# A change to a kernel

A Trainium2 kernel in raw Bass. Each change is traced through the code before it is run; then its result is given, and at the end why.

## The inputs

From the reference program:

~~~python
D_MODEL = 1024
BATCH = 1
SEQ = 256
DEPTH = 1
DEC_BATCH = 8
DEC_SEQ = 1
PAST_LEN = 2048
PAGE_SIZE = 128
GLA_HEADS = 4
GLA_KEY_WIDTH = D_MODEL // 2
GLA_VAL_WIDTH = D_MODEL
GLA_DK = GLA_KEY_WIDTH // GLA_HEADS
GLA_DV = GLA_VAL_WIDTH // GLA_HEADS
GLA_GATE_RANK = 16
GLA_GATE_TAU = 16.0
GLA_CHUNK = 64
RG_WIDTH = D_MODEL
RG_BLOCKS = 8
RG_BLOCK_W = RG_WIDTH // RG_BLOCKS
CONV_W = 4
RG_C = 8.0
N_BRANCH = 2
N_IN = 2 * GLA_KEY_WIDTH + 2 * GLA_VAL_WIDTH + GLA_GATE_RANK + RG_WIDTH + N_BRANCH * D_MODEL
N_EXPERTS = 32
TOP_K = 4
D_EXPERT = D_MODEL
SWIGLU_LIMIT = 7.0
SWIGLU_ALPHA = 1.702
MOE_BLOCK = 128
DEEPNORM_ALPHA = (2.0 * DEPTH) ** 0.25
DEEPNORM_BETA = (8.0 * DEPTH) ** -0.25
LN_EPS = 1e-5
kernel_name = 'gla_rglru_moe_deepnorm_step'
~~~

The reference program's inputs, by name, type and shape:

~~~text
x_prompt: float32 [1, 256, 1024]
x_sample: float32 [8, 1, 1024]
state_gla: float32 [1, 8, 4, 128, 256]
state_rglru: float32 [1, 8, 1024]
state_conv: float32 [1, 8, 3, 1024]
ln1_g: float32 [1, 1024]
ln1_b: float32 [1, 1024]
w_in: float32 [1, 1024, 6160]
gla_w_a2: float32 [1, 16, 512]
gla_b_a: float32 [1, 512]
gla_norm_g: float32 [1, 1024]
rg_conv_w: float32 [1, 4, 1024]
rg_conv_b: float32 [1, 1024]
rg_w_a: float32 [1, 8, 128, 128]
rg_b_a: float32 [1, 1024]
rg_w_x: float32 [1, 8, 128, 128]
rg_b_x: float32 [1, 1024]
rg_lambda: float32 [1, 1024]
b_merge: float32 [1, 2048]
w_branch: float32 [1, 2, 1024, 1024]
w_o: float32 [1, 1024, 1024]
ln2_g: float32 [1, 1024]
ln2_b: float32 [1, 1024]
router_w: float32 [1, 1024, 32]
router_b: float32 [1, 32]
moe_w_gu: float32 [1, 32, 1024, 2048]
moe_b_gu: float32 [1, 32, 2048]
moe_w_down: float32 [1, 32, 1024, 1024]
moe_b_down: float32 [1, 32, 1024]
~~~

## The kernel

This version passes the check below. Parts that the changes do not touch are left out, as marked.

~~~python
from contextlib import ExitStack
import concourse.bass as bass
from concourse import mybir
F32 = mybir.dt.float32
BF16 = mybir.dt.bfloat16
I32 = mybir.dt.int32
ALU = mybir.AluOpType
ACT = mybir.ActivationFunctionType
AX_X = mybir.AxisListType.X
P = 128
D = 1024
NB = D // P
SEQ, DEC = 256, 8
T = SEQ + DEC
H, DK, DV = 4, 128, 256
CH = 64
NCH = SEQ // CH
RANK = 16
CW = 4
CIN = CW - 1 + SEQ + DEC * CW
COUT = CIN - (CW - 1)
E = 32
CAP = 64
PAIRS = E // 2
PASSES = -(-T // CAP)
F = D
ALPHA = 2.0 ** 0.25
EPS = 1e-5
LIMIT, SWISH = 7.0, 1.702
TILES = [(0, P), (P, P), (2 * P, DEC)]
NT = len(TILES)
FAR = 4096.0
WCOL = 256
SLOT = NB * T
PACK = {}
# ... lines 36 to 41 left out
NPACK = _at
OUT_CONVP, OUT_CONVS, OUT_HP, OUT_HS = 0, 24, 24 + 192, 24 + 192 + 8
NOUT = OUT_HS + NB * DEC
# ... lines 45 to 58 left out
def build(nc, xT, w_in, w_branch, w_o, gla_w_a2, rg_w_a, rg_w_x, state_gla, pack, b_gu, ln1_g, ln1_b, ln2_g, ln2_b,
          router_b, w_gu, w_down, b_down, y_prompt, y_sample, gla_prompt, gla_sample, small):
    jobs = mixer_jobs()
    job = {n: i for i, n in enumerate(jobs)}
    q0, k0, v0, g0 = 0, H * DK, 2 * H * DK, 2 * H * DK + D
    low0 = g0 + D
# ... lines 65 to 67 left out
    def add_tiles(name, matrix, col, blocks):
        for b in range(0, blocks, 2):
            tiles.append((name, b, matrix, col + b * P))
# ... lines 71 to 78 left out
    add_tiles("wo", w_o[0], 0, NB)
    tile_of = {f"{n}{b + j}": (i, j) for i, (n, b, _, _) in enumerate(tiles) for j in range(2)}
    with ExitStack() as ctx:
        def sb(name, shape, dt=F32):
            return ctx.enter_context(nc.sbuf_tensor(name, shape, dt))
        def ps(name, shape):
            return ctx.enter_context(nc.psum_tensor(name, shape, F32))
        def sem(name):
            return ctx.enter_context(nc.semaphore(name))
# ... lines 88 to 93 left out
        arena = sb("arena", [P, 10 * SLOT])
        def slot(i, first=0, size=SLOT):
            return arena[:, i * SLOT + first:i * SLOT + first + size]
        def blocks(ap, n):
            return ap.rearrange("p (n t) -> p n t", n=n)
        HALF = H * T
# ... lines 100 to 107 left out
        kT = blocks(slot(8, 0, HALF), H)
        qT = blocks(slot(8, HALF, HALF), H)
        vT = blocks(slot(9), NB)
        za = blocks(slot(2, 0, HALF), H)
        zb = blocks(slot(2, HALF, HALF), H)
        bc = blocks(slot(3, 0, HALF), H)
        eb = blocks(slot(3, HALF, HALF), H)
        enb = blocks(slot(5, 0, HALF), H)
        kd = blocks(slot(5, HALF, HALF), H)
        qe = blocks(slot(4, 0, HALF), H)
        ke = blocks(slot(4, HALF, HALF), H)
        gT = blocks(slot(6), NB)
        vtok = slot(0, 0, NT * D).rearrange("p (t n) -> p t n", t=NT)
        kdt = slot(2, 0, NT * H * DK).rearrange("p (t n) -> p t n", t=NT)
        scs = slot(2, NT * H * DK, 8 * CH).rearrange("p (g t) -> p g t", t=CH)
        otok = slot(8, 0, NT * D).rearrange("p (t n) -> p t n", t=NT)
        mgla = blocks(slot(3), NB)
        mrg = blocks(slot(5), NB)
        oT = blocks(slot(4), NB)
        merged = blocks(slot(2), NB)
        yT = blocks(slot(0), NB)
        ytok = slot(8, 0, NT * D).rearrange("p (t n) -> p t n", t=NT)
        x1 = slot(5, 0, NT * D).rearrange("p (t n) -> p t n", t=NT)
        x1T = blocks(slot(4), NB)
        ln1 = slot(7, 0, 2 * D).rearrange("p (a n) -> p a n", a=2)
        ln2 = slot(3, 0, 2 * D).rearrange("p (a n) -> p a n", a=2)
        yacc = blocks(slot(4), NB)
        xg = blocks(slot(2, 0, NB * 2 * CAP), NB)
        HF = F // 2
        x_flat = x_in[:, :, :].rearrange("p n t -> p (n t)")
        eo = x_flat[:, 0:D]
        wpick = x_flat[:, D:D + NT * 2 * CAP].rearrange("p (t c) -> p t c", t=NT)
        pick = x_flat[:, D + 384:D + 384 + NT * CAP].bitcast(BF16).rearrange("p (t c) -> p t c", t=NT)
        swT = x_flat[:, D + 576:D + 576 + T]
        gbuf, ubuf, tbuf, sbuf_ = (slot(8, i * HF, HF) for i in range(4))
        act_s = slot(9, 0, HF)
        act_t = slot(2, D, HF).rearrange("p (c s) -> p c s", c=4)
        xparts = [[slot(0, (3 * t + part) * HF, HF).bitcast(BF16) for part in range(3)] for t in range(2)]
        xparts.append([slot(9, 960, HF).bitcast(BF16), slot(9, 960 + HF, HF).bitcast(BF16),
                       slot(2, D + HF, HF).bitcast(BF16)])
        b3 = slot(1, 1024, F).bitcast(BF16)[0:3 * E, :]
        braw = gu_w[0:3 * E, 4, :]
        y2 = slot(0, 0, NT * D).rearrange("p (t n) -> p t n", t=NT)
        consts = sb("consts", [P, NPACK])
        def con(name):
            a, w = PACK[name]
            return consts[:, a:a + w]
        conv_w, conv_b = blocks(con("conv_w"), NB), con("conv_b")
        router_w = blocks(con("router_w"), NB)
        ident = sb("ident", [P, P])
        before = sb("before", [P, P])
        ones = sb("ones", [P, P])
        causal = sb("causal", [P, CH])
        keep = sb("keep", [P, T])
        iota = sb("iota", [P, CAP])
        low_w = sb("low_w", [P, NB, RANK])
        a2 = sb("a2", [RANK, H * DK])
        lowT = sb("lowT", [RANK, T])
        rb = sb("rb", [P, E])
        Sg = sb("Sg", [P, H, DV])
        km = slot(9, 1088, 2 * H * DK)[0:DEC, :].rearrange("p (a n) -> p a n", a=2)
        ebl = sb("ebl", [P, H, NCH])
        ebd = sb("ebd", [P, H, DEC])
        qd = sb("qd", [P, H, DEC])
        odT = sb("odT", [P, NB, DEC])
        sp_ = sb("sp_", [P, 5, NB])
        st = sb("st", [P, NT, H, 6])
        mv = sb("mv", [P, NT, H, 2])
        rs = sb("rs", [P, 2, NT * H])
        st1 = sb("st1", [P, NT, 2, 6])
        mv1 = sb("mv1", [P, NT, 2])
        rs1 = sb("rs1", [P, 2, NT])
        outs = sb("outs", [P, NOUT])
        lg = sb("lg", [P, NT, E])
        mx = sb("mx", [P, NT, 8])
        eq = sb("eq", [P, NT, E])
        cum = sb("cum", [P, NT, E])
        cum2 = sb("cum2", [P, NT, E])
        sel = sb("sel", [P, NT, E])
        ex = sb("ex", [P, NT, E])
        red = sb("red", [P, 4, NT])
        flag = sb("flag", [P, 1], I32)
        lgT = slot(6, 1100, T)[0:E, :]
        before16 = sb("before16", [P, P], BF16)
        ones16 = sb("ones16", [P, P], BF16)
        sel16 = sb("sel16", [P, NT, E], BF16)
        lgt_full, lgt_read = sem("lgt_full"), sem("lgt_read")
        NRX = (PASSES + 1) * E
        routes = slot(5, NT * D, 2 * NT * NRX)
        rankx = routes[:, 0:NT * NRX].rearrange("p (t e) -> p t e", t=NT)
        wtx = routes[:, NT * NRX:2 * NT * NRX].rearrange("p (t e) -> p t e", t=NT)
        keep3 = sb("keep3", [P, NT * E])
        nmu = sb("nmu", [P, NT])
        swt_last, last_full, scat_last, xp_zero = (sem(n) for n in ("swt_last", "last_full", "scat_last", "xp_zero"))
        xp_r1_small = sem("xp_r1_small")
        which = sb("which", [3 * E, CAP])
        eid = sb("eid", [3 * E, E + 1])
        oh = sb("oh", [3 * E, CAP], BF16)
        pool4 = ps("pool4", [P, 4, 512])
        ub = ps("ub", [P, 2, 512])
        ob = ps("ob", [P, 2, 512])
        GATE, UP, DOWN, ACTT = (pool4[:, i, :] for i in range(4))
        GATH, SCAT, SCAT2 = ub, ob, ub
        last_bank = [ub[:, 0, :], ub[:, 1, :], ob[:, 1, :], pool4[:, 2, :], pool4[:, 3, :], ob[:, 0, :]]
        tile_in = [sem(f"tile_in{i}") for i in range(4)]
        filled = [sem(f"filled{i}") for i in range(4)]
        drained = [sem(f"drained{i}") for i in range(4)]
        x_landed, pack_in, low_in, a2_in, gate_in = (sem(n) for n in ("x_landed", "pack_in", "low_in", "a2_in", "gate_in"))
        ln_in, ln2_in, rb_in, bdn_in = (sem(n) for n in ("ln_in", "ln2_in", "rb_in", "bdn_in"))
        dst_in = [sem(f"dst_in{i}") for i in range(4)]
        dst_out = [sem(f"dst_out{i}") for i in range(4)]
        stored = sem("stored")
        stored_early = sem("stored_early")
        pool_c = sem("pool_c")
        dve = sem("dve_step")
        act = sem("act_step")
        conv_done, rg_exp, rg_root, rg_rooted, rg_done = (sem(n) for n in ("conv_done", "rg_exp", "rg_root", "rg_rooted", "rg_done"))
        z_abs, z_min, z_ln, b_done, b_exp, gla_in = (sem(n) for n in ("z_abs", "z_min", "z_ln", "b_done", "b_exp", "gla_in"))
        gsig = sem("gsig")
        o_full, o_read, u_full, s_done = (sem(n) for n in ("o_full", "o_read", "u_full", "s_done"))
        km_done, d_full, d_done, od_full, od_sb = (sem(n) for n in ("km_done", "d_full", "d_done", "od_full", "od_sb"))
        o_var, o_std, o_norm = (sem(n) for n in ("o_var", "o_std", "o_norm"))
        y_var, y_std, y_norm, x1_done = (sem(n) for n in ("y_var", "y_std", "y_norm", "x1_done"))
# ... lines 231 to 235 left out
        braw_in, b3_step, oh_ready = sem("braw_in"), sem("b3_step"), sem("oh_ready")
        eo_last, xp_hi, xp_mid, xp_lo, xp_r1, xp_r2 = (
            sem(n) for n in ("eo_last", "xp_hi", "xp_mid", "xp_lo", "xp_r1", "xp_r2"))
        eo_zero, x1_small = sem("eo_zero"), sem("x1_small")
        act_tr, actt_ready = sem("act_tr"), sem("actt_ready")
# ... lines 241 to 246 left out
        def bank(name):
            return pool4[:, job[name] % 4, :]
        def open_job(eng, name):
            i = job[name]
            if i >= 4:
                eng.wait_ge(drained[i % 4], i // 4)
        def wait_filled(eng, name):
            eng.wait_ge(filled[job[name] % 4], job[name] // 4 + 1)
        def wait_drained(eng, name):
            eng.wait_ge(drained[job[name] % 4], job[name] // 4 + 1)
# ... lines 257 to 259 left out
            def __init__(self, eng, s):
                self.eng, self.s, self.n, self.base = eng, s, 0, 0
            def done(self, ins):
                ins.then_inc(self.s, 1)
                self.n += 1
            def settle(self):
                self.eng.wait_ge(self.s, self.base + self.n)
        def moe_loops(eng, body):
            with eng.Fori(0, PAIRS) as pair:
                body(pair, pair)
            eng.wait_ge(flag_done, 1)
            over = eng.value_load(flag[0:1, 0:1], min_val=0, max_val=1)
            with eng.If(over == 1):
                with eng.Fori(1, PASSES) as turn:
                    with eng.Fori(0, PAIRS) as pair:
                        body(turn * PAIRS + pair, pair)
        block = ctx.enter_context(nc.Block())
        @block.sync
        def _(sp):
            sp.dma_start(x_in[:, :, :], xT).then_inc(x_landed, 16)
            for i, (name, b, matrix, col) in enumerate(tiles):
                if i >= 4:
                    former = tiles[i - 4]
                    wait_filled(sp, f"{former[0]}{former[1] + 1}")
                sp.dma_start(ring[:, i % 4, :, :],
                             matrix[:, col:col + WCOL].rearrange("(k p) n -> p k n", p=P)).then_inc(tile_in[i % 4], 16)
                if i == 0:
                    sp.dma_start(consts[:, :], pack).then_inc(pack_in, 16)
                    sp.dma_start(low_w[:, :, :], w_in[0, :, low0:low0 + RANK].rearrange("(k p) n -> p k n", p=P)
                                 ).then_inc(low_in, 16)
                    sp.dma_start(a2[:, :], gla_w_a2[0]).then_inc(a2_in, 16)
                if i == 2:
                    for part in range(3):
                        sp.dma_start(braw[part * E:(part + 1) * E, :], b_gu[0]).then_inc(braw_in, 16)
                if i == 1:
                    sp.dma_start(gate_w[:, 0, :, :], rg_w_a[0].rearrange("n c d -> c n d")).then_inc(gate_in, 16)
                    sp.dma_start(gate_w[:, 1, :, :], rg_w_x[0].rearrange("n c d -> c n d")).then_inc(gate_in, 16)
            sp.wait_ge(b3_step, 9)
            for i in range(4):
                sp.wait_ge(dst_out[i], 32)
            def body(it, pair):
                for j in range(2):
                    n = it * 2 + j
                    for k in range(NB):
                        sp.wait_ge(gu_used, n * NB + k + 1)
                        sp.dma_start(gu_w[:, k, :], w_gu[0, bass.ds(pair * 2 + j, 1), k * P:(k + 1) * P, :]
                                     .rearrange("e p n -> (e p) n")).then_inc(gu_in[k], 16)
                    for k in range(NB):
                        sp.wait_ge(dn_used, n * NB + k + 1)
                        sp.dma_start(dn_w[:, k, :], w_down[0, bass.ds(pair * 2 + j, 1), k * P:(k + 1) * P, :]
                                     .rearrange("e p n -> (e p) n")).then_inc(dn_in[k], 16)
            moe_loops(sp, body)
            for t, (first, rows) in enumerate(TILES):
                sp.wait_ge(y2_done, t + 1)
                dst = y_prompt[0, first:first + rows, :] if t < 2 else y_sample.rearrange("b s d -> (b s) d")
                sp.dma_start(dst, y2[0:rows, t, :]).then_inc(stored, 16)
            sp.wait_ge(stored, 16 * NT)
        @block.gpsimd
        def _(pool):
# ... lines 319 to 340 left out
                       allow_small_or_imprecise_dtypes=True).then_inc(pool_c, 1)
            pool.wait_ge(pool_c, 13)
            g.iota(eid[:, 0:E], pattern=[[1, E]], base=0, channel_multiplier=0,
                   allow_small_or_imprecise_dtypes=True).then_inc(pool_c, 1)
            pool.wait_ge(pool_c, 14)
            g.memset(eid[:, E:E + 1], 0.0).then_inc(pool_c, 1)
            pool.wait_ge(braw_in, 48)
            n = 0
            for part in range(3):
                r = slice(part * E, (part + 1) * E)
                if n:
                    pool.wait_ge(b3_step, n)
                for _ in range(part):
                    g.tensor_copy(b3[r, :], braw[r, :]).then_inc(b3_step, 1)
                    pool.wait_ge(b3_step, n + 1)
                    g.tensor_tensor(braw[r, :], braw[r, :], b3[r, :], ALU.subtract).then_inc(b3_step, 1)
                    n += 2
                    pool.wait_ge(b3_step, n)
                g.tensor_copy(b3[r, :], braw[r, :]).then_inc(b3_step, 1)
                n += 1
            pool.wait_ge(b3_step, n)
            pool.wait_ge(pool_c, 15)
            for b in range(DEC):
                i = b % 4
                if b >= 4:
                    pool.wait_ge(d_done, b - 3)
                    pool.wait_ge(od_full, b - 3)
                    pool.dma_start(gla_sample[0, b - 4].rearrange("h p v -> p h v"),
                                   dstate[i].rearrange("p (h v) -> p h v", h=H)).then_inc(dst_out[i], 16)
                    pool.wait_ge(dst_out[i], 16)
                pool.dma_start(dstate[i].rearrange("p (h v) -> p h v", h=H),
                               state_gla[0, b].rearrange("h p v -> p h v")).then_inc(dst_in[i], 16)
                if b == 3:
                    pool.dma_start(rb[:, :], router_b.partition_broadcast(P).rearrange("p a e -> p (a e)")).then_inc(rb_in, 16)
            for b in range(4, DEC):
                pool.wait_ge(d_done, b + 1)
                pool.wait_ge(od_full, b + 1)
                pool.dma_start(gla_sample[0, b].rearrange("h p v -> p h v"),
                               dstate[b % 4].rearrange("p (h v) -> p h v", h=H)).then_inc(dst_out[b % 4], 16)
            pool.wait_ge(s_done, NCH * H)
            pool.dma_start(gla_prompt[0, 0].rearrange("h p v -> p h v"), Sg[:, :, :]).then_inc(stored_early, 16)
            pool.wait_ge(small_done, 4)
            pool.dma_start(small, outs[:, :]).then_inc(stored_early, 16)
            wait_filled(pool, "b17")
            wait_filled(pool, "b16")
            pool.dma_start(ln1[:, 0, :], ln1_g.partition_broadcast(P).rearrange("p a e -> p (a e)")).then_inc(ln_in, 16)
            pool.dma_start(ln1[:, 1, :], ln1_b.partition_broadcast(P).rearrange("p a e -> p (a e)")).then_inc(ln_in, 16)
            wait_drained(pool, "b07")
            pool.dma_start(ln2[:, 0, :], ln2_g.partition_broadcast(P).rearrange("p a e -> p (a e)")).then_inc(ln2_in, 16)
            pool.dma_start(ln2[:, 1, :], ln2_b.partition_broadcast(P).rearrange("p a e -> p (a e)")).then_inc(ln2_in, 16)
            wait_drained(pool, "wo7")
            g.memset(eo, 0.0).then_inc(eo_zero, 1)
            pool.wait_ge(eo_zero, 1)
            pool.dma_start(eo[0:E, :], b_down[0]).then_inc(bdn_in, 16)
            pool.wait_ge(ln_in, 32)
            pool.wait_ge(y_norm, 1)
            y = x1[0:DEC, 2, :]
            g.tensor_tensor(y, ytok[0:DEC, 2, :], ln1[0:DEC, 0, :], ALU.mult).then_inc(x1_small, 1)
            pool.wait_ge(x1_small, 1)
            g.tensor_tensor(y, y, ln1[0:DEC, 1, :], ALU.add).then_inc(x1_small, 1)
            pool.wait_ge(x1_small, 2)
            for t, (first, rows) in enumerate(TILES):
                y = ytok[0:rows, t, :]
                if t:
                    pool.wait_ge(xp_r2, t)
                if t == 2:
                    pool.wait_ge(xp_hi, NT)
                    g.tensor_tensor(y, x1[0:rows, t, :], xparts[t][0][0:rows, :], ALU.subtract).then_inc(xp_r1_small, 1)
                pool.wait_ge(xp_mid, t + 1)
                g.tensor_tensor(y, y, xparts[t][1][0:rows, :], ALU.subtract).then_inc(xp_r2, 1)
            for i in range(4):
                pool.wait_ge(dst_out[i], 32)
            pool.wait_ge(stored_early, 32)
        @block.tensor
        def _(pe):
            mm = nc.tensor.matmul
            def project(name, rhs):
                i, half = tile_of[name]
                pe.wait_ge(tile_in[i % 4], 16 * (i // 4 + 1))
                open_job(pe, name)
                for k in range(NB):
                    last = mm(bank(name)[:, 0:T], ring[:, i % 4, k, half * P:(half + 1) * P], rhs[:, k, :],
                              start=(k == 0), stop=(k == NB - 1))
                last.then_inc(fl(name), 1)
            def turn(name, pieces):
                open_job(pe, name)
                for out, in_ in pieces:
                    rows = in_.shape[0]
                    last = nc.tensor.transpose(out, in_, ident[0:rows, 0:rows])
                last.then_inc(fl(name), 1)
            pe.wait_ge(x_landed, 16)
            for n in range(NB):
                project(f"xr{n}", x_in)
            open_job(pe, "low")
            pe.wait_ge(low_in, 16)
            for k in range(NB):
                last = mm(bank("low")[0:RANK, 0:T], low_w[:, k, :], x_in[:, k, :], start=(k == 0), stop=(k == NB - 1))
            last.then_inc(fl("low"), 1)
            for n in range(H):
                project(f"k{n}", x_in)
            pe.wait_ge(gate_in, 32)
            for n in range(NB):
                pe.wait_ge(conv_done, n + 1)
                for w, name in enumerate((f"r{n}", f"i{n}")):
                    open_job(pe, name)
                    mm(bank(name)[:, 0:T], gate_w[:, w, n, :], xc[:, n, :], start=True, stop=True).then_inc(fl(name), 1)
            for n in range(H):
                project(f"q{n}", x_in)
            for n in range(NB):
                project(f"v{n}", x_in)
            wait_drained(pe, "low")
            pe.wait_ge(a2_in, 16)
            for h in range(H):
                open_job(pe, f"z{h}")
                mm(bank(f"z{h}")[:, 0:T], a2[:, h * DK:(h + 1) * DK], lowT[:, :], start=True, stop=True
                   ).then_inc(fl(f"z{h}"), 1)
            for n in range(NB):
                project(f"g{n}", x_in)
            pe.wait_ge(pool_c, 10)
            for n in range(NB):
                wait_drained(pe, f"v{n}")
            for t, (first, rows) in enumerate(TILES):
                for s in range(2):
                    name = f"vt{t}{s}"
                    turn(name, [(bank(name)[0:rows, c * P:(c + 1) * P], vT[:, 4 * s + c, first:first + rows])
                                for c in range(4)])
            pe.wait_ge(gla_in, 4)
            for t, (first, rows) in enumerate(TILES):
                name = f"kt{t}"
                turn(name, [(bank(name)[0:rows, h * DK:(h + 1) * DK], kd[:, h, first:first + rows]) for h in range(H)])
            open_job(pe, "sc")
            for c in range(NCH):
                p0, cols = (c % 2) * CH, slice(c * CH, (c + 1) * CH)
                for h in range(H):
# ... lines 475 to 478 left out
            def chunk(c):
# ... lines 480 to 483 left out
                for h in range(H):
# ... lines 485 to 489 left out
                    if c:
                        last = mm(out, qe[:, h, cols], Sg[:, h, :], start=False, stop=True)
                last.then_inc(o_full, 1)
                for h in range(H):
# ... lines 494 to 533 left out
            for n in range(NB):
                name = f"ot{n}"
                turn(name, [(bank(name)[:, first:first + rows], otok[0:rows, t, n * P:(n + 1) * P])
                            for t, (first, rows) in enumerate(TILES)])
            for n in range(NB):
                wait_drained(pe, f"ot{n}")
# ... lines 540 to 543 left out
            for s in range(2):
# ... lines 545 to 549 left out
                for n in range(4 * s, 4 * s + 4):
                    wait_drained(pe, f"wo{n}")
                for t, (first, rows) in enumerate(TILES):
                    name = f"yt{t}{s}"
                    turn(name, [(bank(name)[0:rows, c * P:(c + 1) * P], yT[:, 4 * s + c, first:first + rows])
                                for c in range(4)])
            pe.wait_ge(y_norm, NT)
            def logits(k):
                wait_drained(pe, f"xt{k}")
                return mm(ob[0:E, 0, 0:T], router_w[:, k, :], x1T[:, k, :], start=(k == 0), stop=(k == NB - 1))
            for n in range(NB):
                name = f"xt{n}"
                turn(name, [(bank(name)[:, first:first + rows], ytok[0:rows, t, n * P:(n + 1) * P])
                            for t, (first, rows) in enumerate(TILES)])
                if n >= 3:
                    logits(n - 3)
# ... lines 566 to 569 left out
            turn("lg", [(bank("lg")[0:rows, t * E:(t + 1) * E], lgT[:, first:first + rows])
                        for t, (first, rows) in enumerate(TILES)])
            pe.wait_ge(sel_done, 2)
            open_job(pe, "rk")
            for t in range(NT):
                for s in range(t + 1):
                    mm(bank("rk")[:, t * E:(t + 1) * E], (before16 if s == t else ones16)[:, :], sel16[:, s, :],
                       start=(s == 0), stop=(s == t))
            for s in range(NT):
                last = mm(bank("rk")[:, NT * E:(NT + 1) * E], ones16[:, :], sel16[:, s, :], start=(s == 0), stop=(s == NT - 1))
            last.then_inc(fl("rk"), 1)
            def gather():
                for n in range(NB):
                    for t in range(NT):
                        for part in range(3):
                            last = mm(GATH[:, n // 4, n % 4 * P:(n % 4 + 1) * P], xparts[t][part][:, n * P:(n + 1) * P],
                                      pick[:, t, :], start=(t == 0 and part == 0), stop=(t == NT - 1 and part == 2))
                last.then_inc(gath_done, 1)
            def turn_weights(done):
                for t, (first, rows) in enumerate(TILES):
                    last = nc.tensor.transpose(SCAT[:, 0, first:first + rows], wpick[0:rows, t, :],
                                               ident[0:rows, 0:rows])
                last.then_inc(done, 1)
            pe.wait_ge(xp_lo, NT)
            pe.wait_ge(picked, 1)
            gather()
            wait_drained(pe, "rk")
            pe.wait_ge(bdn_in, 16)
            def body(it, pair):
                for j in range(2):
# ... lines 600 to 614 left out
                    if j == 0:
# ... lines 616 to 619 left out
                        for d in range(4):
# ... lines 621 to 624 left out
                            last.then_inc(scat_done, 1)
                    else:
                        pe.wait_ge(picked, it + 2)
                        pe.wait_ge(scat_read, it * 5 + 6)
# ... lines 629 to 644 left out
            u = 0
            for t, (first, rows) in enumerate(TILES):
                for s in range(2):
                    if u >= 2:
# ... lines 649 to 661 left out
        def _(sc):
# ... lines 663 to 670 left out
            for n in range(NB):
                wait_filled(sc, f"xr{n}")
                nc.scalar.copy(cin[:, n, CW - 1:CW - 1 + SEQ], bank(f"xr{n}")[:, 0:SEQ])
                nc.scalar.copy(cin[:, n, 2 * (CW - 1) + SEQ:CIN:CW], bank(f"xr{n}")[:, SEQ:T]).then_inc(dr(f"xr{n}"), 1)
            wait_filled(sc, "low")
            nc.scalar.copy(lowT[:, :], bank("low")[0:RANK, 0:T]).then_inc(dr("low"), 1)
            for h in range(H):
                wait_filled(sc, f"k{h}")
                nc.scalar.copy(kT[:, h, :], bank(f"k{h}")[:, 0:T]).then_inc(dr(f"k{h}"), 1)
            for n in range(NB):
                for name, dst, bias in ((f"r{n}", rgate, "b_r"), (f"i{n}", igate, "b_i")):
# ... lines 682 to 693 left out
            for n in range(4):
                wait_filled(sc, f"v{n}")
                nc.scalar.copy(vT[:, n, :], bank(f"v{n}")[:, 0:T]).then_inc(dr(f"v{n}"), 1)
            sc.wait_ge(rg_root, 1)
            a(root, root, ACT.Sqrt).then_inc(rg_rooted, 1)
            for n in range(4, NB):
                wait_filled(sc, f"v{n}")
                nc.scalar.copy(vT[:, n, :], bank(f"v{n}")[:, 0:T]).then_inc(dr(f"v{n}"), 1)
            sc.wait_ge(rg_done, 2)
            for h in range(H):
# ... lines 704 to 708 left out
            a(zb, zb, ACT.Ln, bias=1.0).then_inc(z_ln, 1)
            sc.wait_ge(b_done, 1)
            a(eb, bc, ACT.Exp, scale=1.0 / 16).then_inc(b_exp, 1)
            a(enb, bc, ACT.Exp, scale=-1.0 / 16).then_inc(b_exp, 1)
            sc.wait_ge(b_done, 2)
            a(zb[:, :, 0:SEQ], zb[:, :, 0:SEQ], ACT.Exp, scale=-1.0 / 16).then_inc(b_exp, 1)
            for n in range(NB):
                wait_filled(sc, f"g{n}")
                a(gT[:, n, :], bank(f"g{n}")[:, 0:T], ACT.Sigmoid).then_inc(gsig, 1)
            for t, (first, rows) in enumerate(TILES):
                for s in range(2):
                    name = f"vt{t}{s}"
                    wait_filled(sc, name)
                    nc.scalar.copy(vtok[0:rows, t, s * 512:(s + 1) * 512], bank(name)[0:rows, :]).then_inc(dr(name), 1)
            def merge_gate(n):
                wait_filled(sc, f"m{n}")
                dst = mgla[:, n, :] if n < NB else mrg[:, n - NB, :]
                a(dst, bank(f"m{n}")[:, 0:T], ACT.Sigmoid, bias=con("b_merge")[:, n:n + 1]).then_inc(dr(f"m{n}"), 1)
            sc.wait_ge(gla_in, 5)
            for name in ("kt0", "kt1", "kt2"):
                wait_filled(sc, name)
            for c in range(NCH):
                if c % 2 == 1:
                    sc.wait_ge(o_full, c + 1)
                    nc.scalar.copy(otok[:, c // 2, :], ob[:, :, :].rearrange("p a n -> p (a n)")).then_inc(o_read, 1)
                merge_gate(2 * c)
                merge_gate(2 * c + 1)
            for b in range(DEC):
                merge_gate(NB + b)
            sc.wait_ge(od_full, DEC)
            nc.scalar.copy(odT[:, :, :].rearrange("p n b -> p (n b)"), ob[:, 0, 0:NB * DEC]).then_inc(od_sb, 1)
            sc.wait_ge(o_var, 1)
            a(rs[:, 0, 0:2 * H], rs[:, 0, 0:2 * H], ACT.Sqrt).then_inc(o_std, 1)
            for s in range(2):
                wait_filled(sc, f"od{s}")
                nc.scalar.copy(otok[0:DEC, 2, s * 512:(s + 1) * 512], bank(f"od{s}")[0:DEC, :]).then_inc(dr(f"od{s}"), 1)
            sc.wait_ge(o_var, 2)
            a(rs[0:DEC, 0, 2 * H:3 * H], rs[0:DEC, 0, 2 * H:3 * H], ACT.Sqrt).then_inc(o_std, 1)
            for n in range(NB):
                wait_filled(sc, f"ot{n}")
            for s in range(2):
                for t, (first, rows) in enumerate(TILES):
                    name = f"yt{t}{s}"
                    wait_filled(sc, name)
                    nc.scalar.copy(ytok[0:rows, t, s * 512:(s + 1) * 512], bank(name)[0:rows, :]).then_inc(dr(name), 1)
            sc.wait_ge(y_var, 1)
            a(rs1[:, 0, :], rs1[:, 0, :], ACT.Sqrt).then_inc(y_std, 1)
            def x1_hi(t):
                rows = TILES[t][1]
                if t == 2:
                    sc.wait_ge(x1_small, 2)
                    sc.wait_ge(xp_zero, 3)
                else:
                    sc.wait_ge(x1_done, t + 1)
                nc.scalar.copy(xparts[t][0][0:rows, :], x1[0:rows, t, :]).then_inc(xp_hi, 1)
            def x1_mid(t):
                rows = TILES[t][1]
                if t == 2:
                    sc.wait_ge(xp_r1_small, 1)
                else:
                    sc.wait_ge(xp_r1, t + 1)
                nc.scalar.copy(xparts[t][1][0:rows, :], ytok[0:rows, t, :]).then_inc(xp_mid, 1)
            for n in range(NB):
                wait_filled(sc, f"xt{n}")
                a(x1T[:, n, :], bank(f"xt{n}")[:, 0:T], ACT.Identity, bias=con("ln1_b")[:, n:n + 1],
                  scale=con("ln1_g")[:, n:n + 1]).then_inc(dr(f"xt{n}"), 1)
                if n in (4, 6):
                    x1_hi((n - 4) // 2)
            x1_mid(0)
            sc.wait_ge(lgt_full, 1)
            nc.scalar.copy(lgT, ob[0:E, 0, 0:T]).then_inc(lgt_read, 1)
            x1_mid(1)
            x1_hi(2)
            x1_mid(2)
            sc.wait_ge(lg_done, 1)
            a(ex[:, :, :], ex[:, :, :], ACT.Exp).then_inc(ex_done, 1)
            for t, (first, rows) in enumerate(TILES):
                sc.wait_ge(xp_r2, t + 1)
                nc.scalar.copy(xparts[t][2][0:rows, :], ytok[0:rows, t, :]).then_inc(xp_lo, 1)
            sc.wait_ge(gath_done, 1)
            nc.scalar.copy(xg, GATH[:, :, :].rearrange("p a n -> p (a n)").rearrange("p (n c) -> p n c", n=NB)
                           ).then_inc(xg_ready, 1)
            nc.scalar.copy(rs[0:1, 0, 0:1], ident[0:1, 0:1]).then_inc(eo_ready, 1)
            def body(it, pair):
                for j in range(2):
                    n = it * 2 + j
                    sc.wait_ge(gclip, n + 1)
                    a(sbuf_, gbuf, ACT.Sigmoid, scale=SWISH).then_inc(sig_done, 1)
                    sc.wait_ge(act_tr, n + 1)
                    nc.scalar.copy(act_t, ACTT.rearrange("p (c s) -> p c s", c=4)).then_inc(actt_ready, 1)
                    if j == 1:
                        sc.wait_ge(gath_done, it + 2)
                        nc.scalar.copy(xg, GATH[:, :, :].rearrange("p a n -> p (a n)").rearrange("p (n c) -> p n c", n=NB)
                                       ).then_inc(xg_ready, 1)
                    sc.wait_ge(dn_used, n * NB + 2 * NB)
                    sc.wait_ge(scat_done, it * 5 + 5)
                    for s in range(2):
                        last = nc.scalar.copy(eo[j * CAP:(j + 1) * CAP, s * HF:(s + 1) * HF],
                                              DOWN[s * CAP:(s + 1) * CAP, :])
                    last.then_inc(eo_ready, 1)
            moe_loops(sc, body)
            nc.scalar.copy(rs[0:1, 0, 1:2], ident[0:1, 0:1]).then_inc(eo_last, 1)
            for t, (first, rows) in enumerate(TILES):
                sc.wait_ge(y2_var, t + 1)
                a(rs1[0:rows, 0, t:t + 1], rs1[0:rows, 0, t:t + 1], ACT.Sqrt).then_inc(y2_std, 1)
        @block.vector
        def _(v):
            me = Steps(v, dve)
            V = nc.vector
            stt, tt, ts = V.scalar_tensor_tensor, V.tensor_tensor, V.tensor_scalar
            me.done(V.memset(cin[:, :, 0:CW - 1], 0.0))
            v.wait_ge(pack_in, 16)
            me.done(V.tensor_copy(cin[:, :, CW - 1 + SEQ:CIN].rearrange("p n (b f) -> p n b f", f=CW)[:, :, :, 0:CW - 1],
                                  con("conv0").rearrange("p (n b f) -> p n b f", n=NB, b=DEC)))
            me.settle()
            me.done(ts(sp_[:, 2, :], con("lam"), -1.0, 0.0, ALU.mult, ALU.max))
            me.settle()
            v.wait_ge(z_ln, 1)
            me.done(tt(sp_[:, 2, :], sp_[:, 2, :], sp_[:, 1, :], ALU.add))
            me.settle()
            me.done(ts(sp_[:, 3, :], sp_[:, 2, :], -8.0, None, ALU.mult))
            ts(sp_[:, 4, :], sp_[:, 2, :], 8.0, None, ALU.mult).then_inc(z_min, 1)
            for n in range(NB):
                wait_drained(v, f"xr{n}")
                w = lambda j: conv_w[:, n, j:j + 1]
                tmp = ctmp[:, 0, :]
                me.settle()
                if n:
                    v.wait_ge(conv_done, n)
                me.done(ts(tmp, cin[:, n, 0:COUT], w(0), conv_b[:, n:n + 1], ALU.mult, ALU.add))
                me.settle()
                for j in range(1, CW - 1):
                    nxt = ctmp[:, j % 2, :]
                    me.done(stt(nxt, cin[:, n, j:j + COUT], w(j), tmp, ALU.mult, ALU.add))
                    me.settle()
                    tmp = nxt
                me.done(stt(xc[:, n, SEQ:T], cin[:, n, SEQ + 2 * (CW - 1):CIN:CW], w(CW - 1),
                            tmp[:, SEQ + CW - 1:COUT:CW], ALU.mult, ALU.add))
                stt(xc[:, n, 0:SEQ], cin[:, n, CW - 1:CW - 1 + SEQ], w(CW - 1), tmp[:, 0:SEQ], ALU.mult, ALU.add
                    ).then_inc(conv_done, 1)
# ... lines 849 to 908 left out
            for n in range(NB):
                v.wait_ge(gsig, n + 1)
                stt(gT[:, n, :], bank(f"g{n}")[:, 0:T], con("norm_g")[:, n:n + 1], gT[:, n, :], ALU.mult, ALU.mult
                    ).then_inc(dr(f"g{n}"), 1)
            for t, (first, rows) in enumerate(TILES):
                name = f"kt{t}"
                wait_filled(v, name)
# ... lines 916 to 920 left out
            def k_row(b):
                ts(km[:, b % 2, :], kdt[0:DEC, 2, :], ident[0:DEC, b:b + 1], None, ALU.mult).then_inc(km_done, 1)
# ... lines 923 to 926 left out
            for c in range(NCH):
                for h in range(H):
# ... lines 929 to 935 left out
                    if c:
                        stt(Sg[:, h, :], Sg[:, h, :], ebl[:, h, c:c + 1], u, ALU.mult, ALU.add).then_inc(s_done, 1)
                    else:
                        V.tensor_copy(Sg[:, h, :], u).then_inc(s_done, 1)
            def norm_stats(tiles_):
                for t in tiles_:
# ... lines 942 to 964 left out
            def normalise(t):
                rows = TILES[t][1]
                for h in range(H):
                    o = otok[0:rows, t, h * DV:(h + 1) * DV]
                    last = ts(o, o, mv[0:rows, t, h, 0:1], rs[0:rows, 1, t * H + h:t * H + h + 1], ALU.subtract, ALU.mult)
                last.then_inc(o_norm, 1)
# ... lines 971 to 979 left out
            for s in range(2):
                wait_drained(v, f"od{s}")
            norm_stats([2])
            v.wait_ge(o_std, 2)
            me.done(V.reciprocal(rs[0:DEC, 1, 2 * H:3 * H], rs[0:DEC, 0, 2 * H:3 * H]))
            me.settle()
            normalise(2)
            for n in range(NB):
                wait_drained(v, f"g{n}")
            for n in range(NB):
                wait_filled(v, f"ot{n}")
                tt(oT[:, n, :], bank(f"ot{n}")[:, 0:T], gT[:, n, :], ALU.mult).then_inc(dr(f"ot{n}"), 1)
            for n in range(NB):
                wait_drained(v, f"m{n}")
                wait_drained(v, f"b1{n}")
            for n in range(NB):
                wait_filled(v, f"b0{n}")
                me.done(tt(mgla[:, n, :], bank(f"b0{n}")[:, 0:T], mgla[:, n, :], ALU.mult))
                me.settle()
                tt(merged[:, n, :], merged[:, n, :], mgla[:, n, :], ALU.add).then_inc(dr(f"b0{n}"), 1)
            v.wait_ge(x_landed, 16)
            for n in range(NB):
                wait_filled(v, f"wo{n}")
                stt(yT[:, n, :], x_in[:, n, :], ALPHA, bank(f"wo{n}")[:, 0:T], ALU.mult, ALU.add).then_inc(dr(f"wo{n}"), 1)
                if n in (1, 3):
                    V.memset(xparts[2][n // 2], 0.0).then_inc(xp_zero, 1)
            me.done(V.memset(mv1[:, :, :], 1.0))
            me.done(V.tensor_copy(before16[:, :], before[:, :]))
            me.done(V.tensor_copy(ones16[:, :], ones[:, :]))
            for t in (sel, sel16, ex):
                me.done(V.memset(t[:, :, :], 0.0))
            me.done(V.memset(keep3[:, :], 1.0))
            me.settle()
            me.done(V.memset(keep3[:, 0:NT * E:E], 0.0))
            for s in range(2):
                for t, (first, rows) in enumerate(TILES):
                    wait_drained(v, f"yt{t}{s}")
                    me.done(V.bn_stats(st1[0:rows, t, s, :], ytok[0:rows, t, s * 512:(s + 1) * 512]))
            me.settle()
            for t, (first, rows) in enumerate(TILES):
                me.done(V.bn_aggr(mv1[0:rows, t, :], st1[0:rows, t, :, :].rearrange("p a b -> p (a b)")))
            me.settle()
            ts(rs1[:, 0, :], mv1[:, :, 1], EPS, None, ALU.add).then_inc(y_var, 1)
            v.wait_ge(y_std, 1)
            me.done(V.reciprocal(rs1[:, 1, :], rs1[:, 0, :]))
            me.settle()
            for t in (2, 0, 1):
                rows = TILES[t][1]
                ts(ytok[0:rows, t, :], ytok[0:rows, t, :], mv1[0:rows, t, 0:1], rs1[0:rows, 1, t:t + 1],
                   ALU.subtract, ALU.mult).then_inc(y_norm, 1)
            v.wait_ge(ln_in, 32)
            v.wait_ge(y_norm, NT)
            for t in range(2):
                me.done(tt(x1[:, t, :], ytok[:, t, :], ln1[:, 0, :], ALU.mult))
            me.settle()
            for t in range(2):
                tt(x1[:, t, :], x1[:, t, :], ln1[:, 1, :], ALU.add).then_inc(x1_done, 1)
            V.memset(xparts[2][2], 0.0).then_inc(xp_zero, 1)
            for n in range(NB):
                wait_filled(v, f"xt{n}")
            for t, (first, rows) in enumerate(TILES[:2]):
                v.wait_ge(xp_hi, t + 1)
                tt(ytok[0:rows, t, :], x1[0:rows, t, :], xparts[t][0][0:rows, :], ALU.subtract).then_inc(xp_r1, 1)
            v.wait_ge(rb_in, 16)
            wait_filled(v, "lg")
            me.done(tt(lg[:, 0:2, :], bank("lg")[:, 0:2 * E].rearrange("p (t e) -> p t e", e=E),
                       rb[:, :].unsqueeze(1).to_broadcast([P, 2, E]), ALU.add))
            tt(lg[0:DEC, 2, :], bank("lg")[0:DEC, 2 * E:3 * E], rb[0:DEC, :], ALU.add).then_inc(dr("lg"), 1)
            wait_drained(v, "lg")
            me.settle()
            for t in range(NT):
                me.done(V.max(mx[:, t, :], lg[:, t, :]))
            me.settle()
            fourth = mx[:, :, 3:4].to_broadcast([P, NT, E])
            flat = lambda ap: ap[:, :, :].rearrange("p t e -> p (t e)")
            me.done(tt(eq[:, :, :], lg[:, :, :], fourth, ALU.is_equal))
            me.done(tt(cum2[:, :, :], lg[:, :, :], fourth, ALU.is_gt))
            me.settle()
            me.done(V.tensor_tensor_scan(flat(cum), keep3[:, :], flat(eq), 0.0, ALU.mult, ALU.add))
            me.done(V.reduce_sum(red[:, 1, :], cum2[:, :, :], AX_X))
            me.settle()
            me.done(tt(cum[:, :, :], cum[:, :, :], red[:, 1, :].unsqueeze(2).to_broadcast([P, NT, E]), ALU.add))
            me.settle()
            me.done(stt(flat(eq), flat(cum), 4.0, flat(eq), ALU.is_le, ALU.mult))
            me.settle()
            for s in (sel16, sel):
                tt(s[:, 0:2, :], cum2[:, 0:2, :], eq[:, 0:2, :], ALU.add).then_inc(sel_done, 1)
                tt(s[0:DEC, 2, :], cum2[0:DEC, 2, :], eq[0:DEC, 2, :], ALU.add).then_inc(sel_done, 1)
            v.wait_ge(sel_done, 4)
            tt(ex[:, :, :], lg[:, :, :], mx[:, :, 0:1].to_broadcast([P, NT, E]), ALU.subtract).then_inc(lg_done, 1)
            me.done(ts(eq[:, :, :], sel[:, :, :], -FAR, FAR, ALU.mult, ALU.add))
            me.settle()
            wait_filled(v, "rk")
            me.done(tt(rankx[:, :, 0:E], eq[:, :, :], bank("rk")[:, 0:NT * E].rearrange("p (t e) -> p t e", e=E), ALU.add))
            V.reduce_max(red[:, 0, 0:1], bank("rk")[:, NT * E:(NT + 1) * E], AX_X).then_inc(dr("rk"), 1)
            me.settle()
            iota4 = iota[:, :].unsqueeze(1).unsqueeze(1).to_broadcast([P, NT, 2, CAP])
            def choose(first):
                tt(pick.rearrange("p t (j c) -> p t j c", j=2), iota4,
                   rankx[:, :, first].unsqueeze(3).to_broadcast([P, NT, 2, CAP]), ALU.is_equal).then_inc(picked, 1)
            wait_drained(v, "rk")
            choose(slice(0, 2))
            V.memset(rs[0:1, 1, 0:1], 0.0).then_inc(gu_read, 1)
            V.memset(rs[0:1, 1, 1:2], 0.0).then_inc(scat_read, 1)
            v.wait_ge(pool_c, 15)
            def one_hot(first):
                ts(oh[:, :], which[:, :], eid[:, first], None, ALU.is_equal).then_inc(oh_ready, 1)
            v.wait_ge(b3_step, 9)
            one_hot(slice(0, 1))
            v.wait_ge(ex_done, 1)
            me.done(tt(ex[:, :, :], ex[:, :, :], sel[:, :, :], ALU.mult))
            me.settle()
            me.done(V.reduce_sum(red[:, 1, :], ex[:, :, :], AX_X))
            me.done(V.memset(wpick[:, :, :], 0.0))
            me.done(V.memset(yacc, 0.0))
            me.settle()
            me.done(ts(red[:, 1, :], red[:, 1, :], 1e-30, None, ALU.max))
            me.settle()
            me.done(V.reciprocal(red[:, 3, :], red[:, 1, :]))
            me.settle()
            me.done(tt(wtx[:, :, 0:E], ex[:, :, :], red[:, 3, :].unsqueeze(2).to_broadcast([P, NT, E]), ALU.mult))
            me.settle()
            V.tensor_copy(wpick[:, :, 0:E], wtx[:, :, 0:E]).then_inc(wpicked, 1)
# ... lines 1103 to 1139 left out
            STEP = 2
# ... lines 1141 to 1160 left out
            def finish(t):
                rows = TILES[t][1]
                y = y2[0:rows, t, :]
                me.done(stt(y, y, mv1[0:rows, t, 0:1], ln2[0:rows, 0, :], ALU.subtract, ALU.mult))
                v.wait_ge(y2_std, t + 1)
                me.done(V.reciprocal(rs1[0:rows, 1, t:t + 1], rs1[0:rows, 0, t:t + 1]))
                me.settle()
                stt(y, y, rs1[0:rows, 1, t:t + 1], ln2[0:rows, 1, :], ALU.mult, ALU.add).then_inc(y2_done, 1)
            v.wait_ge(fin_read, 2 * NT)
            for t, (first, rows) in enumerate(TILES):
                for s in range(2):
                    u, y = 2 * t + s, y2[0:rows, t, s * 512:(s + 1) * 512]
# ... lines 1173 to 1183 left out
_NAMES = ("xT", "w_in", "w_branch", "w_o", "gla_w_a2", "rg_w_a", "rg_w_x", "state_gla", "pack", "moe_b_gu", "ln1_g", "ln1_b",
          "ln2_g", "ln2_b", "router_b", "moe_w_gu", "moe_w_down", "moe_b_down")
_OUTS = (("y_prompt", (1, SEQ, D)), ("y_sample", (DEC, 1, D)), ("gla_prompt", (1, 1, H, DK, DV)),
         ("gla_sample", (1, DEC, H, DK, DV)), ("small", (P, NOUT)))
def kernel(**inputs):
# ... lines 1189 to 1192 left out
    def channels(a):
        a = np.moveaxis(a, -1, 0)
        a = a.reshape((-1, P) + a.shape[1:])
        return np.moveaxis(a, 1, 0)
# ... lines 1197 to 1210 left out
    for name in _NAMES:
        a = np.ascontiguousarray(x[name])
        arrays[f"in_{name}"] = a
        args.append(nc.dram_tensor(f"in_{name}", a.shape, mybir.dt.from_np(a.dtype), kind="ExternalInput").ap())
    for name, shape in _OUTS:
        args.append(nc.dram_tensor(f"out_{name}", shape, F32, kind="ExternalOutput").ap())
# ... lines 1217 to 1219 left out
    def rows(a, inner):
        a = a.reshape((P, NB) + inner)
        return np.moveaxis(a, (1, 0), (-2, -1)).reshape(inner + (D,))
# ... lines 1223 to 1229 left out
~~~

## The check

Each version is built for the chip and then run in the instruction-level simulator with its race detector on. The run must end, and the outputs must be finite and agree with the reference within bounds. A version can fail by a data race, a semaphore race, a deadlock, NaN or inf, wrong values, a read of memory that it has not written, or a refusal by the build. The simulator fills memory that was never written with NaN and refuses most reads of bytes that still belong to an earlier tile.

## Change 1, to the kernel above

~~~diff
--- before.py
+++ after.py
@@ -166,6 +166,7 @@
         rb = sb("rb", [P, E])
         Sg = sb("Sg", [P, H, DV])
         km = slot(9, 1088, 2 * H * DK)[0:DEC, :].rearrange("p (a n) -> p a n", a=2)
+        rest = [ytok[:, 0, :], ytok[:, 1, :], Sg[:, :, :].rearrange("p h v -> p (h v)")]
         ebl = sb("ebl", [P, H, NCH])
         ebd = sb("ebd", [P, H, DEC])
         qd = sb("qd", [P, H, DEC])
@@ -399,18 +400,19 @@
             pool.wait_ge(x1_small, 1)
             g.tensor_tensor(y, y, ln1[0:DEC, 1, :], ALU.add).then_inc(x1_small, 1)
             pool.wait_ge(x1_small, 2)
-            for t, (first, rows) in enumerate(TILES):
-                y = ytok[0:rows, t, :]
-                if t:
-                    pool.wait_ge(xp_r2, t)
+            pool.wait_ge(stored_early, 32)
+            for i, t in enumerate((2, 0, 1)):
+                rows = TILES[t][1]
+                y = rest[t][0:rows, :]
                 if t == 2:
-                    pool.wait_ge(xp_hi, NT)
+                    pool.wait_ge(xp_hi, 1)
                     g.tensor_tensor(y, x1[0:rows, t, :], xparts[t][0][0:rows, :], ALU.subtract).then_inc(xp_r1_small, 1)
-                pool.wait_ge(xp_mid, t + 1)
+                else:
+                    pool.wait_ge(xp_r2, i)
+                pool.wait_ge(xp_mid, i + 1)
                 g.tensor_tensor(y, y, xparts[t][1][0:rows, :], ALU.subtract).then_inc(xp_r2, 1)
             for i in range(4):
                 pool.wait_ge(dst_out[i], 32)
-            pool.wait_ge(stored_early, 32)
         @block.tensor
         def _(pe):
             mm = nc.tensor.matmul
@@ -767,24 +769,24 @@
                     sc.wait_ge(xp_r1_small, 1)
                 else:
                     sc.wait_ge(xp_r1, t + 1)
-                nc.scalar.copy(xparts[t][1][0:rows, :], ytok[0:rows, t, :]).then_inc(xp_mid, 1)
+                nc.scalar.copy(xparts[t][1][0:rows, :], rest[t][0:rows, :]).then_inc(xp_mid, 1)
             for n in range(NB):
                 wait_filled(sc, f"xt{n}")
                 a(x1T[:, n, :], bank(f"xt{n}")[:, 0:T], ACT.Identity, bias=con("ln1_b")[:, n:n + 1],
                   scale=con("ln1_g")[:, n:n + 1]).then_inc(dr(f"xt{n}"), 1)
-                if n in (4, 6):
-                    x1_hi((n - 4) // 2)
+                if n in (3, 4, 6):
+                    x1_hi({3: 2, 4: 0, 6: 1}[n])
+            x1_mid(2)
             x1_mid(0)
             sc.wait_ge(lgt_full, 1)
             nc.scalar.copy(lgT, ob[0:E, 0, 0:T]).then_inc(lgt_read, 1)
             x1_mid(1)
-            x1_hi(2)
-            x1_mid(2)
+            for i, t in enumerate((2, 0, 1)):
+                rows = TILES[t][1]
+                sc.wait_ge(xp_r2, i + 1)
+                nc.scalar.copy(xparts[t][2][0:rows, :], rest[t][0:rows, :]).then_inc(xp_lo, 1)
             sc.wait_ge(lg_done, 1)
             a(ex[:, :, :], ex[:, :, :], ACT.Exp).then_inc(ex_done, 1)
-            for t, (first, rows) in enumerate(TILES):
-                sc.wait_ge(xp_r2, t + 1)
-                nc.scalar.copy(xparts[t][2][0:rows, :], ytok[0:rows, t, :]).then_inc(xp_lo, 1)
             sc.wait_ge(gath_done, 1)
             nc.scalar.copy(xg, GATH[:, :, :].rearrange("p a n -> p (a n)").rearrange("p (n c) -> p n c", n=NB)
                            ).then_inc(xg_ready, 1)
@@ -1038,7 +1040,7 @@
             for n in range(NB):
                 wait_filled(v, f"xt{n}")
             for t, (first, rows) in enumerate(TILES[:2]):
-                v.wait_ge(xp_hi, t + 1)
+                v.wait_ge(xp_hi, t + 2)
                 tt(ytok[0:rows, t, :], x1[0:rows, t, :], xparts[t][0][0:rows, :], ALU.subtract).then_inc(xp_r1, 1)
             v.wait_ge(rb_in, 16)
             wait_filled(v, "lg")
~~~

### Trace

1. The diff, in order.
- Layout: new list `rest`, holding `ytok[:, 0, :]`, `ytok[:, 1, :]` and `Sg` flattened to [128, 1024] F32. No allocation.
- Pool: `stored_early >= 32` moves from the end to before the residual loop. The loop runs t = 2, 0, 1. Tile 2 residuals go to `Sg[0:8]` instead of `ytok[0:8, 2]`. The waits on `xp_hi`, `xp_r2` and `xp_mid` are renumbered.
- Scalar `x1_mid`: reads `rest[t]`.
- Scalar xt loop: `x1_hi(2)` at n = 3, then 0 at n = 4 and 1 at n = 6. `x1_mid` runs 2, 0, 1. The `xp_lo` copies move ahead of `lg_done` and the Exp.
- Vector: `xp_hi` threshold becomes `t + 2`.

2. Build legality. `ytok` and `Sg` both exist before `rest`. `Sg` is [128, 4, 256], so "p h v -> p (h v)" gives 1024 contiguous floats, and `rest[2][0:8, :]` matches `x1[0:8, 2, :]` and `xparts[2][0][0:8, :]`, which is 512 floats viewed as 1024 bf16. Pool operands are all SBUF, so the PSUM ban does not arise. All operands start at partition 0. Nothing illegal is introduced.

3. Who still uses `Sg` when Pool writes it? The printed writers are Vector, `V.tensor_copy(Sg[:, h, :], u)` and the `stt` with `s_done`. Besides that `stt`, which also reads `Sg`, the readers are PE, `mm(out, qe[:, h, cols], Sg[:, h, :]...)`, and the store `pool.dma_start(gla_prompt[0, 0]..., Sg[:, :, :])`. Pool issues that store after `s_done >= 16`, all 4 × 4 updates. The store and the `small` store each add 16 to `stored_early`, and Pool now waits for 32 before writing. The Trainium skill, on DMA, says an intermediate count proves nothing while the full increment means the data landed; 32 is the full sum of both, so the source has been read.
The last PE read of `Sg`, in chunk 3, must precede Vector's c = 3 overwrite, whose wait lies in partly omitted lines that the diff does not touch. Given that order, s_done carries it to Pool. No later printed line names `Sg`. The write is ordered.

4. Could the moved wait hang? Both `stored_early` stores were issued earlier on Pool, after `s_done` and `small_done` waits that Pool already passed before the ln1 loads. The DMAs depend on nothing later. The wait only delays Pool.

5. `xp_hi` by hand. Scalar increments: n = 3 gives 1 (tile 2), n = 4 gives 2 (tile 0), n = 6 gives 3 (tile 1). Pool's tile 2 waits for 1: correct tile. Vector's t = 0 waits for 2 and t = 1 for 3: correct tiles. All increments come from Scalar, whose queue the skill gives as strict FIFO, so no other increment can satisfy a threshold.

6. Does `x1_hi(2)` at n = 3 wait for something behind itself? It needs `x1_small >= 2` and `xp_zero >= 3`.
- `x1_small`: Pool needs `ln_in` 32, `y_norm >= 1` and the `wo7` drain. Vector normalises t = 2 first, so `y_norm` 1 is tile 2. Vector's `y_std` comes from a Sqrt earlier on Scalar.
- `xp_zero`: memsets at wo n = 1 and n = 3, then `V.memset(xparts[2][2], 0.0)` after the two `x1_done` additions. All three precede Vector's `wait_filled(v, f"xt{n}")`.
Thus neither depends on xt4 or later. PE may stall on an undrained xt bank meanwhile, but neither Pool nor Vector needs PE there. No cycle.

7. Tile 2 chain. `x1_hi(2)` writes `xparts[2][0]` (xp_hi = 1). Pool writes `Sg[0:8]` from `x1` and that part, raising `xp_r1_small` to 1. Scalar's `x1_mid(2)` waits for it, reads `rest[2]`, writes `xparts[2][1]`, raising `xp_mid` to 1. Pool waits for `xp_mid >= 1`, which also orders its own earlier write before its second instruction reads y. That instruction raises `xp_r2` to 1. Scalar waits for `xp_r2 >= 1` and copies `rest[2][0:8]` into `xparts[2][2]`. Every byte read in `Sg[0:8]` is the new residual.

8. Tiles 0 and 1. Vector waits for every xt fill, then for xp_hi 2 and 3, and overwrites `ytok[:, 0]` and `ytok[:, 1]`, raising xp_r1 to 1 and 2. `x1_mid(0)` waits for xp_r1 1 and brings xp_mid to 2; `x1_mid(1)` waits for 2 and brings it to 3. Pool's i = 1, t = 0 waits xp_r2 1 and xp_mid 2; i = 2, t = 1 waits xp_r2 2 and xp_mid 3. Each xp_mid count is the increment for that tile, and each xp_r2 count is that of the tile before it in the loop. Scalar's low copies wait xp_r2 2 and 3 respectively. The three parts match the right tiles, so values are unchanged.

9. Is `ytok[0:8, 2]` hurt by losing the old `xp_hi >= NT` wait? That wait guarded an in-place overwrite while PE transposes read the tile. Nothing overwrites `ytok` tile 2 there now; xt4 to xt7 still read the normalised rows. Its later MoE overlap, slot 9 columns 0 to 960 with `act_s`, comes behind the gather, and PE's reads precede that gather in program order. Pool's read of the tile is tied through `x1_small` to Scalar, then through `xp_lo` to PE. That closes it.

10. Memory behind the earlier tile 2 writes. `xparts[2][0]` is slot 9 columns 960 to 1472, just after ytok's end (3072 − 2112 = 960). `xparts[2][1]` is 1472 to 1984, and `xparts[2][2]` slot 2 columns 1536 to 2048. These overlap km and merged, but the Vector memsets already wrote there, and Scalar follows all three through xp_zero 3. Rows 8 to 127 stay zero for the gather.

11. Moving `xp_lo` ahead of Exp. Scalar waits xp_r2 up to 3, which needs Pool, which needs xp_mid 3, already issued by Scalar. The `xp_r1` increments precede Vector's lg wait. Vector's `ex_done` wait comes later and nothing in the residual chain needs Exp. PE still waits `xp_lo >= NT` and `picked >= 1`, and `choose(slice(0, 2))` comes before Vector's `ex_done` wait. `lgt_full` needs xt7 drained, done before that point. No cycle; `xp_lo` still reaches 3 before the gather.

12. Forecast. The bodies partly left out hold the MoE buffers, and no printed line there uses `Sg`. The riskiest new access is Pool's write into `Sg[0:8]` against the prompt-state store; `pool.wait_ge(stored_early, 32)` ahead of it closes that. The renumbered thresholds agree with the new increments on each engine. The version should pass.

Verdict before the run: it passes the check (chance of passing: 92 in 100).

### Result

The version passed the check.

## Why change 1 passed

A near version failed with a data race:

~~~text
RaceCondition: Single-core race (core 0)
WRITE(arena) without proper synchronization with prior op READ(arena) which is PE instruction #868, but this WRITE is only synchronized with PE instructions through #864.
Prior Instruction I-1947 :  PE Matmult out=[dt.float32@pool4_set+1792:[[2048, 128], [1, 8]]] in=[dt.float32@ident_set:[[128, 8], [1, 8]], dt.float32@arena_set+19456:[[21120, 8], [1, 128]]] start_tensor_calc=True stop_tensor_calc=True is_transpose=True tile_size=(32, 128) tile_position=(0, 0)  update:S[filled3]++1
[cut]
~~~

From that version to this one:

~~~diff
--- before.py
+++ after.py
@@ -167,4 +167,5 @@
         Sg = sb("Sg", [P, H, DV])
         km = slot(9, 1088, 2 * H * DK)[0:DEC, :].rearrange("p (a n) -> p a n", a=2)
+        rest = [ytok[:, 0, :], ytok[:, 1, :], Sg[:, :, :].rearrange("p h v -> p (h v)")]
         ebl = sb("ebl", [P, H, NCH])
         ebd = sb("ebd", [P, H, DEC])
@@ -400,7 +401,8 @@
             g.tensor_tensor(y, y, ln1[0:DEC, 1, :], ALU.add).then_inc(x1_small, 1)
             pool.wait_ge(x1_small, 2)
+            pool.wait_ge(stored_early, 32)
             for i, t in enumerate((2, 0, 1)):
                 rows = TILES[t][1]
-                y = ytok[0:rows, t, :]
+                y = rest[t][0:rows, :]
                 if t == 2:
                     pool.wait_ge(xp_hi, 1)
@@ -412,5 +414,4 @@
             for i in range(4):
                 pool.wait_ge(dst_out[i], 32)
-            pool.wait_ge(stored_early, 32)
         @block.tensor
         def _(pe):
@@ -769,5 +770,5 @@
                 else:
                     sc.wait_ge(xp_r1, t + 1)
-                nc.scalar.copy(xparts[t][1][0:rows, :], ytok[0:rows, t, :]).then_inc(xp_mid, 1)
+                nc.scalar.copy(xparts[t][1][0:rows, :], rest[t][0:rows, :]).then_inc(xp_mid, 1)
             for n in range(NB):
                 wait_filled(sc, f"xt{n}")
@@ -784,5 +785,5 @@
                 rows = TILES[t][1]
                 sc.wait_ge(xp_r2, i + 1)
-                nc.scalar.copy(xparts[t][2][0:rows, :], ytok[0:rows, t, :]).then_inc(xp_lo, 1)
+                nc.scalar.copy(xparts[t][2][0:rows, :], rest[t][0:rows, :]).then_inc(xp_lo, 1)
             sc.wait_ge(lg_done, 1)
             a(ex[:, :, :], ex[:, :, :], ACT.Exp).then_inc(ex_done, 1)
~~~

The easiest place to break is Pool's early residual for tile 2. `pool.wait_ge(xp_hi, 1)` is met once Scalar has copied tile 2's first part after xt3, while PE may still have xt4 to xt7 to transpose out of `ytok`. The deciding line is `y = rest[t][0:rows, :]`: for t = 2 it writes `Sg`, and `pool.wait_ge(stored_early, 32)` first ensures that the prompt-state store has finished with `Sg`.

The near version had `y = ytok[0:rows, t, :]`. Its message shows what that does. The input offset 19456 is 16896 (slot 8) + 2048 (tile 2) + 512, which is column block 4 of `ytok` tile 2. The output offset 1792 is bank 3, column 256. So #868 is xt4's tile 2 transpose. From xt3's last transpose, one logits matmul and three transposes count exactly from #864 to #868, so the write was ordered only through xt3. The cut message does not name the write; it is likely Pool's first subtract for tile 2.

The rule is from the code and message: an overwrite of what another engine reads needs a wait covering the last read. The older kernel had it through `pool.wait_ge(xp_hi, NT)`, reached only after all xt banks were filled.

On a chip. No chip run of this version is shown, and a pass in the simulator leaves that open.

The trace in hindsight. The forecast was right, and step 9 decided it: it saw that the lost `xp_hi >= NT` wait had guarded PE's transposes, and that nothing in the residual loop overwrites tile 2 of `ytok` now. Steps 3 to 5 support it with `stored_early` at 32 and the `xp_hi` counts 1, 2, 3.

One false detail in step 9: "slot 9 columns 0 to 960 with `act_s`". HF is 512, so `act_s` covers columns 0 to 512; 960 is where tile 2 of `ytok` ends. The conclusion is unaffected.

Step 3 rested on left-out lines for PE's last `Sg` read, step 11 for `lgt_full`, and step 12 for the MoE bodies. The pass settles those for the simulator's check only.

To carry over. When a change lowers a semaphore threshold so that an in-place overwrite starts earlier, list every other engine still reading that buffer and check whether the old threshold covered those reads. If the write moves to a reused buffer instead, check that a wait covers that buffer's last reader, DMA stores included.
